# A change to a kernel

A Trainium2 kernel in raw Bass. Each change is traced through the code before it is run; then its result is given, and at the end why.

## The inputs

From the reference program:

~~~python
D_MODEL = 1024
BATCH = 1
SEQ = 512
DEPTH = 2
DEC_BATCH = 8
DEC_SEQ = 8
PAST_LEN = 2048
PAGE_SIZE = 128
N_MIXERS = 2
N_ATTN_LAYERS = (DEPTH + 1) // 2
N_GLA_LAYERS = DEPTH // 2
EPS = 1e-6
WINDOW = 128
HEAD_DIM = 64
N_HEADS = D_MODEL // HEAD_DIM
N_KV_HEADS = 4
GROUP = N_HEADS // N_KV_HEADS
Q_DIM = N_HEADS * HEAD_DIM
KV_DIM = N_KV_HEADS * HEAD_DIM
GLA_HEADS = 4
GLA_DK = D_MODEL // 2
GLA_DV = D_MODEL
GLA_DK_HEAD = GLA_DK // GLA_HEADS
GLA_DV_HEAD = GLA_DV // GLA_HEADS
GLA_GATE_RANK = 16
GLA_GATE_NORMALIZER = 16.0
GLA_CHUNK = 64
GLA_IN_DIM = 2 * GLA_DK + 2 * GLA_DV + GLA_GATE_RANK
D_FF = -(-(8 * D_MODEL) // (3 * 256)) * 256
kernel_name = 'swa_gla_hybrid_decode_step'
_drawn_inputs = setup_inputs
def setup_inputs(seed: int = 0) -> dict:
    key = jax.random.key(seed)
    ks = jax.random.split(key, 18)
    f32 = jnp.float32
    nrm = lambda k, shape, scale: jax.random.normal(k, shape, f32) * scale
    return {
        'x_prompt': nrm(ks[0], (BATCH, SEQ, D_MODEL), 1.0),
        'x_sample': nrm(ks[1], (DEC_BATCH, DEC_SEQ, D_MODEL), 1.0),
        'cache_k': nrm(ks[2], (N_ATTN_LAYERS, DEC_BATCH, WINDOW, N_KV_HEADS, HEAD_DIM), 1.0),
        'cache_v': nrm(ks[3], (N_ATTN_LAYERS, DEC_BATCH, WINDOW, N_KV_HEADS, HEAD_DIM), 1.0),
        'state_gla': nrm(ks[4], (N_GLA_LAYERS, DEC_BATCH, GLA_HEADS, GLA_DK_HEAD, GLA_DV_HEAD), 1.0),
        'norm_mix': 1.0 + nrm(ks[5], (DEPTH, D_MODEL), 0.05),
        'norm_ffn': 1.0 + nrm(ks[6], (DEPTH, D_MODEL), 0.05),
        'norm_final': 1.0 + nrm(ks[7], (D_MODEL,), 0.05),
        'w_attn_in': nrm(ks[8], (N_ATTN_LAYERS, D_MODEL, Q_DIM + 2 * KV_DIM), D_MODEL ** -0.5),
        'w_attn_out': nrm(ks[9], (N_ATTN_LAYERS, Q_DIM, D_MODEL), Q_DIM ** -0.5),
        'attn_sinks': nrm(ks[10], (N_ATTN_LAYERS, N_HEADS), 0.5),
        'w_gla_in': nrm(ks[11], (N_GLA_LAYERS, D_MODEL, GLA_IN_DIM), D_MODEL ** -0.5),
        'w_gla_gate_up': nrm(ks[12], (N_GLA_LAYERS, GLA_GATE_RANK, GLA_DK), GLA_GATE_RANK ** -0.5),
        'b_gla_gate': nrm(ks[13], (N_GLA_LAYERS, GLA_DK), 0.1),
        'gla_out_norm': 1.0 + nrm(ks[14], (N_GLA_LAYERS, GLA_DV_HEAD), 0.05),
        'w_gla_out': nrm(ks[15], (N_GLA_LAYERS, GLA_DV, D_MODEL), GLA_DV ** -0.5),
        'w_ffn_in': nrm(ks[16], (DEPTH, D_MODEL, 2 * D_FF), D_MODEL ** -0.5),
        'w_ffn_out': nrm(ks[17], (DEPTH, D_FF, D_MODEL), D_FF ** -0.5),
    }
def setup_inputs(seed=0):
    import zlib
    import numpy as np
    out = dict(_drawn_inputs(seed))
    spreads = {}
    factors = {}
    for name, (base, spread) in spreads.items():
        noise = np.random.default_rng([zlib.crc32(name.encode()), seed]).standard_normal(out[name].shape)
        drawn = base * np.exp(spread * noise) if base else spread * noise
        out[name] = __import__('jax').numpy.asarray(drawn.astype(out[name].dtype))
    for name, factor in factors.items():
        out[name] = (out[name] * factor).astype(out[name].dtype)
    return out
~~~

## The kernel

This version passes the check below. Parts that the changes do not touch are left out, as marked.

~~~python
from contextlib import ExitStack
import numpy as np
import concourse.bass as bass
from concourse import mybir
F32 = mybir.dt.float32
FR = mybir.dt.float32r
BF16 = mybir.dt.bfloat16
U8 = mybir.dt.uint8
WIDTH = {F32: 4, FR: 4, BF16: 2, U8: 1}
ALU = mybir.AluOpType
ACT = mybir.ActivationFunctionType
P = 128
D = 1024
KC = D // P
NP_TOK = 512
NB, NT = 8, 8
NS_TOK = NB * NT
N = NP_TOK + NS_TOK
H = N // 2
NQB = NP_TOK // P
TT = NQB + 1
WIN = 128
HD = 64
NKV, GRP = 4, 4
# ... lines 25 to 28 left out
FF = 2816
FC = FF // P
RANK = 16
EPS = 1e-6
NEG = -1.0e30
SLOPES = np.exp2(-8.0 * np.arange(1, NKV * GRP + 1, dtype=np.float32) / np.float32(NKV * GRP)).astype(np.float32)
# ... lines 35 to 47 stand in the diff
class Tally:
    def __init__(self, sem, keys):
        self.sem = sem
        self.value = {k: i + 1 for i, k in enumerate(keys)}
# ... lines 52 to 59 left out
class Chain:
    def __init__(self, eng, sem):
        self.eng, self.sem, self.n = eng, sem, 0
    def link(self, ins):
        self.n += 1
        ins.then_inc(self.sem, 1)
        self.eng.wait_ge(self.sem, self.n)
# ... lines 67 to 70 left out
STEPS = attention_steps()
# ... lines 72 to 78 left out
def attention_fills():
# ... lines 80 to 82 left out
    for (kind, m), (early, late) in room.items():
        parts = [(early, i) for i in ((0, 0, 0, 0) if early < 0 else (0, 0, 1, 2))]
        parts += [(late, i) for i in (0, 0, 0, 1)]
        for c, at in enumerate(parts):
            out.setdefault(at, []).append((kind, m, c))
    parts = [(d, i) for d in range(13, ND) for i in (0, 0, 1, 2)] + [(ND, 0)] * 4
    units = [("o", u, part) for u in range(16) for part in range(2)]
    assert len(parts) == len(units)
    for at, unit in zip(parts, units):
        out.setdefault(at, []).append(unit)
    return out
FILLS = attention_fills()
Q_DONE = {unit[1]: at for (at, _), units in FILLS.items() for unit in units if unit[0] == "q" and unit[2] == KC - 1}
O_DONE = {unit[1]: at for at, units in FILLS.items() for unit in units if unit[0] == "o" and unit[2] == 1}
# ... lines 97 to 102 stand in the diff
        out += head_blocks(h)
    return out
def head_blocks(h):
    return [[("q", 1), ("k", 1), ("r", 0), ("r", 1)], [("q", 2), ("k", 2), ("r", 2), ("r", 3)],
# ... lines 107 to 132 left out
def raw(ap):
    return ap.bitcast(F32)
def build(nc, io):
    with ExitStack() as es:
        def sem(name):
            return es.enter_context(nc.semaphore(name))
        arena = es.enter_context(nc.sbuf_tensor("arena", [P, 212800], U8))
        here = [16512]
        def at(name, off, shape, dt=F32):
            return nc.alloc_sbuf_tensor_at(name, shape, dt, offset=off)
# ... lines 143 to 149 left out
        xhi = sb("xhi", [P, KC, N], FR)
        xlo = sb("xlo", [P, KC, N], FR)
        wst = sb("wst", [P, STAGE, 1024])
        whi = sb("whi", [P, RING, 1024], FR)
        wlo = sb("wlo", [P, RING, 1024], FR)
        acc = sb("acc", [P, N])
        rbc = sb("rbc", [P, N])
        sq = sb("sq", [P, N])
        std = sq
        ident = sb("ident", [P, P])
        mean1 = sb("mean1", [P, P])
        gains = sb("gains", [P, 5, KC])
        rcol = sb("rcol", [P, 8])
        scol = sb("scol", [P, 8])
        epsz = sb("epsz", [P, 2])
        epsc, zero = epsz[:, 0:1], epsz[:, 1:2]
# ... lines 166 to 177 left out
        hhi_at = take(FC * N * 4)
        hlo_at = take(FC * N * 4)
        hhi = at("hhi", hhi_at, [P, FC, N], FR)
        hlo = at("hlo", hlo_at, [P, FC, N], FR)
        tail = take(12480)
        assert here[0] <= 229312, here[0]
# ... lines 184 to 189 stand in the diff
        V = at("V", r1 + 23040, [P, TT, 256])
        PTs = at("PTs", r1 + 28160, [P, 8, P])
        bias = at("bias", r2, [P, 16, 256])
        sbias = at("sbias", r2 + 16384, [P, 4, CTX])
# ... lines 194 to 196 left out
        Vc = at("Vc", tail, [P, NB, 256])
        SC0 = at("SC0", tail + 8192, [P, 4, 260])
# ... lines 199 to 201 left out
        VG = at("VG", r1, [P, TT, D])
# ... lines 203 to 211 left out
        S = at("S", r2 + 11776, [P, NCH, DV])
# ... lines 213 to 224 left out
        ps = es.enter_context(nc.psum_tensor("ps", [P, 8, 512], F32))
# ... lines 226 to 232 left out
        arrived = [sem(f"weights_arrived{i}") for i in range(STAGE)]
        zeroed = sem("zero_written")
        hi_split = sem("weights_hi_split")
        act_split = sem("weights_hi_split_by_scalar")
        w_split = sem("weights_split")
        early_hi, early_split = sem("early_weights_hi"), sem("early_weights_split")
        w_used = sem("blocks_done")
        x_new, sq_done, hi_done = sem("x_updated"), sem("squares_done"), sem("x_hi_done")
        acc_done, lo_done = sem("squares_added"), sem("x_lo_done")
        norm_mm, std_done, rbc_done = sem("norm_summed"), sem("rms_done"), sem("inv_rms_done")
        tile_read = Tally(sem("tile_read"), tiles_in_order())
        g_read, u_read = [sem("g_read0"), sem("g_read1")], [sem("u_read0"), sem("u_read1")]
# ... lines 245 to 251 stand in the diff
        pt_done, pt_read, pv_done = sem("probs_turned"), sem("probs_turned_copied"), sem("pv_done")
        o_hi, o_lo = sem("attn_o_hi"), sem("attn_o_lo")
        unit_done, unit_read = sem("out_unit_done"), sem("out_unit_read")
# ... lines 255 to 260 left out
        v_read = Tally(sem("v_tiles_read"), [(part, t) for part in range(3) for t in range(TT)])
        block = es.enter_context(nc.Block())
        def split_of(n):
            return ((w_split, n + 1) if n < EARLY else (early_split, n + 1 - EARLY) if n < O_HALF
                    else (w_split, n + 1 - LATER))
        def pair(b):
            return ps[:, b:b + 2, 0:H]
# ... lines 268 to 272 left out
        def _(sp):
            w = io["w_blocks"]
            sp.dma_start(wst[:, 0, :], w[0]).then_inc(arrived[0], 16)
            for n in range(1, STAGE):
                if n == 2:
                    for c in range(2, KC):
                        sp.dma_start(x[:, c, :], io["x"][:, c, :]).then_inc(s_x[c], 16)
                sp.dma_start(wst[:, n, :], w[n]).then_inc(arrived[n], 16)
                if n == 2:
# ... lines 282 to 284 left out
                    for name, t in consts:
                        sp.dma_start(t[tuple(slice(None) for _ in t.shape)], io[name]).then_inc(s_const, 16)
            for b in range(4):
                r = slice(32 * b, 32 * b + 32)
                r0 = 64 * (b % 2)
                sp.dma_start(bm[r, :, :], io["bm"][r0:r0 + 32, b // 2::2, :]).then_inc(s_rows, 16)
                for gg in range(2):
                    h = slice(2 * gg, 2 * gg + 2)
                    sp.dma_start(sbias[r, h, :], io["sbias"][32 * gg:32 * gg + 32]).then_inc(s_rows, 16)
                    sp.dma_start(sinks[r, h], io["sinks"][32 * gg:32 * gg + 32]).then_inc(s_rows, 16)
            for n in range(STAGE, O_HALF + STAGE):
                sp.wait_ge(*split_of(n - STAGE))
                if n < B_O0:
                    sp.dma_start(wst[:, n % STAGE, :], w[n]).then_inc(arrived[n % STAGE], 16)
                else:
                    m, c0 = B_O0 + (2 * n - 2 * B_O0) % KC, 512 * (n // O_HALF)
                    sp.dma_start(wst[:, n % STAGE, :].rearrange("p (t c) -> p t c", t=2),
                                 w[m:m + 2, :, c0:c0 + 512].rearrange("t p c -> p t c")
                                 ).then_inc(arrived[n % STAGE], 16)
            def load(n, slot):
                sp.wait_ge(w_split, n - (STAGE - 1 + LATER))
                sp.dma_start(wst[:, slot, :], w[n]).then_inc(arrived[slot], 16)
            with sp.Fori(O_HALF // STAGE + 1, NBLK // STAGE) as r:
                for slot in range(STAGE):
# ... lines 309 to 318 stand in the diff
                if own:
                    pool.wait_ge(arrived[slot], 16 * laps)
                    if not first:
                        pool.wait_ge(w_used, n - (RING - 1))
                    nc.gpsimd.tensor_tensor(whi[:, slot % RING, :], wst[:, slot, :], zero[:, :].broadcast_to([P, 1024]),
                                            ALU.add).then_inc(hi_split, 1)
                pool.wait_ge(hi_split if own else act_split, k)
                nc.gpsimd.tensor_tensor(wlo[:, slot % RING, :], wst[:, slot, :], raw(whi[:, slot % RING, :]),
                                        ALU.subtract).then_inc(w_split, 1)
# ... lines 328 to 330 left out
            for n0, n1, own in HI_PARTS:
                k0 = done[own] + 1
                head = range(n0, n1) if n0 < STAGE else ()
                if n0 < STAGE:
                    pool.wait_ge(w_split, n0)
                for n in head:
                    split(n, n % STAGE, n // STAGE + 1, n < RING, own, k0 + n - n0)
                m0 = n0 + len(head)
                laps = (n1 - m0) // STAGE
                if laps:
                    with pool.Fori(0, laps) as r:
                        for j in range(STAGE):
                            n = m0 + j
                            split(r * STAGE + n, n % STAGE, r + (n // STAGE + 1), False, own, r * STAGE + (k0 + n - n0))
# ... lines 345 to 350 stand in the diff
            def three(out, stat, mov, start, stop):
                mm(out, stat[0], mov[0], start=start, stop=False)
                mm(out, stat[0], mov[1], start=False, stop=False)
                return mm(out, stat[1], mov[0], start=False, stop=stop)
            def feature_block(b, slot, src, c0, nch, first, last, fresh=None, part=None):
                lo, hi = part or (0, nch)
                for c in range(lo, hi):
                    if fresh is not None:
                        pe.wait_ge(lo_done, KC * fresh + c + 1)
                    w = slice(c * P, (c + 1) * P)
                    for a in range(2):
                        s = slice(a * H, (a + 1) * H)
                        ins = three(ps[:, b + a, 0:H], (whi[:, slot, w], wlo[:, slot, w]),
                                    (src[0][:, c0 + c, s], src[1][:, c0 + c, s]),
                                    first and c == 0, last and c == nch - 1)
                return ins
            xs, hs = (xhi, xlo), (hhi, hlo)
            def tile(n, b, src, before=None):
                pe.wait_ge(*split_of(n))
                if before is not None:
                    pe.wait_ge(tile_read.sem, tile_read[before])
                feature_block(b, n % RING, src, 0, KC, True, True).then_inc(w_used, 1)
            def norm_sums(k, b, columns):
                if k == 0:
                    pe.wait_ge(s_const, 16 * N_CONST)
                pe.wait_ge(acc_done, KC * (k + 1))
                for a in range(2):
                    ins = mm(ps[:, b + a, 0:H], mean1[:, :], acc[:, a * H:(a + 1) * H], start=True, stop=True)
                if columns:
                    for t in range(TT):
                        m = min(P, N - t * P)
# ... lines 382 to 388 stand in the diff
                    pe.wait_ge(*split_of(n))
                    for c in range(per):
                        k = i * per + c
                        if fresh is not None:
                            pe.wait_ge(lo_done, KC * fresh + k + 1)
                        if k == norm_before:
                            norm_sums(fresh, 0, True)
                        w = slice(c * width, (c + 1) * width)
# ... lines 397 to 403 stand in the diff
            pe.wait_ge(std_done, 1)
            tile(B_K, 0, xs)
            pe.wait_ge(v_read.sem, v_read[0, 0])
# ... lines 407 to 412 left out
            def scores(d):
                if STEPS[d][0] == "p":
                    _, n, j = STEPS[d]
# ... lines 416 to 418 left out
                    for blk in range(2):
                        i = 2 * j + blk
                        k0 = (i - 1) * P if i else 0
                        c0 = 256 * blk + (0 if i else P)
# ... lines 423 to 438 left out
            def turn(d, blk):
                SC = SCs[d % 2]
                pe.wait_ge(pr_done, PARTS_BEFORE[d] + blk + 1)
                bank = score_bank(d, blk)
# ... lines 443 to 455 left out
            def values(d):
                use = o_use(d)
                bank = (2, 7)[use % 2]
# ... lines 459 to 461 left out
                if STEPS[d][0] == "p":
                    _, n, j = STEPS[d]
# ... lines 464 to 526 left out
            for m in range(KC):
# ... lines 528 to 541 left out
                ins.then_inc(*((w_used, 1) if m % 2 else (even_done, 1)))
            def ffn(l):
                k = 2 * l + 1
                pe.wait_ge(*split_of(B_F1[l]))
                pe.wait_ge(x_new, KC * k - 1)
                feature_block(0, B_F1[l] % RING, xs, 0, KC, True, True, fresh=k).then_inc(w_used, 1)
                norm_sums(k, 4, False)
                pe.wait_ge(*split_of(B_F1[l] + 1))
                pe.wait_ge(x_new, KC * k)
                feature_block(2, (B_F1[l] + 1) % RING, xs, 0, KC, True, True).then_inc(w_used, 1)
                with pe.Fori(1, FC) as f:
                    for u in range(2):
                        pe.wait_ge(w_split, f * 2 + (B_F1[l] + u + 1 - LATER))
                        pe.wait_ge([g_read, u_read][u][l], f)
                        feature_block(2 * u, (B_F1[l] + u) % RING, xs, 0, KC, True, True).then_inc(w_used, 1)
                def down(m, odd, first):
                    if first:
                        pe.wait_ge([g_read, u_read][odd][l], FC)
                    else:
                        pe.wait_ge(d_mul[l], m - 1)
                    for j, nch in enumerate((8, 8, 6)):
                        n = m * 3 + (B_F2[l] + j)
                        pe.wait_ge(w_split, n + (1 - LATER))
                        if first and not odd and j == 0:
                            pe.wait_ge(h_lo[l], FC - 1)
                        if first and not odd and j == 2:
                            pe.wait_ge(h_lo[l], FC)
                        feature_block(2 * odd, (B_F2[l] + 3 * odd + j) % RING, hs, 8 * j, nch, j == 0,
# ... lines 570 to 585 stand in the diff
                if h == 0:
                    pe.wait_ge(s_glac, 16 * N_GLAC)
                else:
                    pe.wait_ge(gv.sem, gv["on", h - 2] if h > 1 else gv["z", 0])
                for a in range(2):
                    ins = mm(ps[:, 4 + a, 0:H], wup[:, h, :], gd[0:RANK, a * H:(a + 1) * H], start=True, stop=True)
                ins.then_inc(gp.sem, gp.one("z", h))
            def scores_and_keys(h):
# ... lines 594 to 598 left out
                for t in range(NQB):
                    ts = slice(t * P, (t + 1) * P)
                    ins = mm(ps[:, 6, ts], k1[:, ts], q1[:, ts], start=True, stop=True)
                ins.then_inc(gp.sem, gp.one("at", h))
                mm(ps[0:NS_TOK, 7, 0:NS_TOK], k1[:, NP_TOK:N], q1[:, NP_TOK:N], start=True,
                   stop=True).then_inc(gp.sem, gp.one("ats", h))
                for t in range(NQB):
                    ts = slice(t * P, (t + 1) * P)
# ... lines 607 to 665 left out
            def project_out(m, c0, c1):
# ... lines 667 to 671 left out
                if c1 == KC:
                    ins.then_inc(w_used, 1)
# ... lines 674 to 697 left out
            project_out(1, 4, 6)
            for m in range(2):
                project_out(m, 6, KC)
            for m in range(2, KC):
# ... lines 702 to 708 stand in the diff
            tt, ts, stt = nc.vector.tensor_tensor, nc.vector.tensor_scalar, nc.vector.scalar_tensor_tensor
            def at_chunk(m):
                return m if isinstance(m, int) else bass.ds(m, 1)
            def chunk(t, m):
                return t[:, m, :] if isinstance(m, int) else t[:, bass.ds(m, 1), :]
            def gain(k, m):
                return gains[:, k, m:m + 1] if isinstance(m, int) else gains[:, k, bass.ds(m, 1)]
            def prepare(k, m, first=False):
                if k < 4:
                    dve.wait_ge(hi_done, m + (KC * k + 1))
                    stt(chunk(xlo, m), chunk(x, m), gain(k, m), raw(chunk(xhi, m)), ALU.mult,
                        ALU.subtract).then_inc(lo_done, 1)
                dve.wait_ge(sq_done, m + (KC * k + 1))
                if first:
                    if k:
                        dve.wait_ge(norm_mm, k)
                    nc.vector.tensor_copy(acc[:, :], sq[:, :]).then_inc(acc_done, 1)
                else:
                    dve.wait_ge(acc_done, m + KC * k)
                    tt(acc[:, :], acc[:, :], sq[:, :], ALU.add).then_inc(acc_done, 1)
            def inv_rms(k, columns):
                dve.wait_ge(std_done, k + 1)
                ins = nc.vector.reciprocal(rbc[:, :], std[:, :])
                if columns:
                    nc.vector.reciprocal(rcol[:, 0:NQB], scol[:, 0:NQB])
# ... lines 734 to 744 stand in the diff
                ins = (tt(dst, pair(b), halves(rbc), ALU.mult) if scale is None else
                       stt(dst, pair(b), scale, halves(rbc), ALU.mult, ALU.mult))
                ins.then_inc(tile_read.sem, tile_read.one(*key))
            dve.wait_ge(arrived[0], 16)
            chain.link(nc.vector.tensor_copy(whi[:, 0, :], wst[:, 0, :]))
            tt(wlo[:, 0, :], wst[:, 0, :], raw(whi[:, 0, :]), ALU.subtract).then_inc(w_split, 1)
            dve.wait_ge(s_gain, 16)
            for m in range(KC):
                dve.wait_ge(s_x[m], 16)
# ... lines 754 to 760 stand in the diff
                ins = ts(full, full, -1.0, None, ALU.mult)
            chain.link(ins)
            def early(n):
                dve.wait_ge(early_hi, n + 1 - EARLY)
                tt(wlo[:, n % RING, :], wst[:, n % STAGE, :], raw(whi[:, n % RING, :]),
                   ALU.subtract).then_inc(early_split, 1)
# ... lines 767 to 775 left out
            def biased(d):
                SC, par = SCs[d % 2], d % 2
                banks = 3 + 2 * par
                if d >= 2:
                    dve.wait_ge(pt_done, PARTS_BEFORE[d - 1])
                if STEPS[d][0] == "p":
                    _, n, j = STEPS[d]
# ... lines 783 to 785 left out
                    for blk in range(2):
                        c0 = 0 if 2 * j + blk else P
# ... lines 788 to 803 left out
            def probs(d, blk):
# ... lines 805 to 808 left out
                if STEPS[d][0] == "p":
                    c0 = 0 if 2 * STEPS[d][2] + blk else P
# ... lines 811 to 829 left out
            def sample_views(t, bank):
                gg, bh = divmod(t, 2)
                src = ps[:, bank, 0:P].rearrange("p (b j k) -> p j b k", b=4, j=GRP)
                tok = slice(NP_TOK + 32 * bh, NP_TOK + 32 * bh + 32)
                return src, [o[:, GRP * gg:GRP * (gg + 1), tok].rearrange("p j (b k) -> p j b k", b=4)
                             for o in (hhi, hlo)]
            def o_low(d):
                use = o_use(d)
                bank = (2, 7)[use % 2]
# ... lines 839 to 871 left out
            def add_projection(k, m):
                tt(cols(x, m), pair(2 * (m % 2)), cols(x, m), ALU.add).then_inc(x_new, 1)
                prepare(k, m, m == 0)
            for m in range(KC):
                dve.wait_ge(*((w_used, O_HALF + m // 2 + 1) if m % 2 else (even_done, m // 2 + 1)))
                tt(cols(x, m), pair(O_BANK[m % 3]), cols(x, m), ALU.add).then_inc(x_new, 1)
# ... lines 878 to 880 left out
            def ffn(l):
                k = 2 * l + 1
                inv_rms(k, False)
                def hidden(f, first):
                    dve.wait_ge(w_used, f * 2 + (B_F1[l] + 1))
                    if not first:
                        dve.wait_ge(silu_done[l], f)
                    tt(halves(gs), pair(0), halves(rbc), ALU.mult).then_inc(g_read[l], 1)
                    dve.wait_ge(w_used, f * 2 + (B_F1[l] + 2))
                    dve.wait_ge(silu_done[l], f + 1)
                    tt(halves(h32), pair(2), halves(sg), ALU.mult).then_inc(u_read[l], 1)
                    dve.wait_ge(h_hi[l], f + 1)
                    tt(chunk(hlo, f), h32[:, :], raw(chunk(hhi, f)), ALU.subtract).then_inc(h_lo[l], 1)
                hidden(0, True)
                with dve.Fori(1, FC) as f:
                    hidden(f, False)
                def down(m, odd, first):
                    dve.wait_ge(w_used, m * 3 + (B_F2[l] + 3))
                    tt(halves(gs), pair(2 * odd), halves(rbc), ALU.mult).then_inc(d_mul[l], 1)
                    dve.wait_ge(d_mul[l], m + 1)
                    tt(chunk(x, m), gs[:, :], chunk(x, m), ALU.add).then_inc(x_new, 1)
# ... lines 902 to 919 stand in the diff
            chain.link(nc.vector.tensor_copy(scanm[:, :], q2[:, :]))
            def prompt_view(t):
                return t[:, 0:NP_TOK].rearrange("p (c k) -> p c k", k=CH)
# ... lines 923 to 926 left out
            def gates(h):
# ... lines 928 to 930 left out
                ts(halves(t1), pair(4), bgate[:, h:h + 1], None, ALU.add).then_inc(gv.sem, gv.one("z", h))
            def decay(h):
                dve.wait_ge(ga.sem, ga["ln", h])
                stt(t1[:, :], t1[:, :], 0.0, t2[:, :], ALU.min, ALU.subtract).then_inc(gv.sem, gv.one("la", h))
                dve.wait_ge(gv.sem, gv["la", h])
                nc.vector.tensor_tensor_scan(bb[:, h % 2, :], scanm[:, :], t1[:, :], 0.0, ALU.mult,
                                             ALU.add).then_inc(gv.sem, gv.one("scan", h))
            def decayed(h):
# ... lines 939 to 948 left out
                tt(q1[:, :], q1[:, :], QK[:, 2 * h, :], ALU.mult).then_inc(gv.sem, gv.one("q1", h))
                dve.wait_ge(ga.sem, ga["e2", h])
                tt(k1[:, :], k1[:, :], QK[:, 2 * h + 1, :], ALU.mult).then_inc(gv.sem, gv.one("k1", h))
# ... lines 952 to 988 left out
                dve.wait_ge(gp.sem, gp["at", h])
# ... lines 990 to 1062 left out
                        if nxt:
                            carried(h + 1)
            turned_outputs(GH - 1)
            for m in range(KC):
# ... lines 1067 to 1075 stand in the diff
            fn = nc.scalar.activation
            def chunk(t, m):
                return t[:, m, :] if isinstance(m, int) else t[:, bass.ds(m, 1), :]
            def gain(k, m):
                return gains[:, k, m:m + 1] if isinstance(m, int) else gains[:, k, bass.ds(m, 1)]
            def prepare(k, m, first=False):
                if k:
                    act.wait_ge(x_new, m + (KC * (k - 1) + 1))
                if k < 4:
                    fn(chunk(xhi, m), chunk(x, m), ACT.Copy, scale=gain(k, m)).then_inc(hi_done, 1)
                if k or not first:
                    act.wait_ge(acc_done, m + KC * k)
                fn(sq[:, :] if isinstance(m, int) else sq[:, :].unsqueeze(1), chunk(x, m),
                   ACT.Square).then_inc(sq_done, 1)
            def rms(k, b, columns):
                act.wait_ge(norm_mm, k + 1)
                ins = fn(halves(std), pair(b), ACT.Sqrt, bias=epsc[:, :])
                if columns:
                    fn(scol[:, 0:NQB], ps[:, 2, 0:2 * NQB].rearrange("p (t e) -> p t e", e=2)[:, :, 0], ACT.Sqrt,
                       bias=epsc[:, :])
                    ins = fn(scol[0:NS_TOK, NQB:TT], ps[0:NS_TOK, 2, 2 * NQB:2 * NQB + 1], ACT.Sqrt,
                             bias=epsc[0:NS_TOK, :])
                ins.then_inc(std_done, 1)
            def early(n):
                act.wait_ge(arrived[n % STAGE], 16 * (n // STAGE + 1))
                act.wait_ge(w_used, n - (RING - 1))
                fn(whi[:, n % RING, :], wst[:, n % STAGE, :], ACT.Copy).then_inc(early_hi, 1)
            act.dma_start(gains[:, :, :], io["gains"]).then_inc(s_gain, 16)
            for c in range(2):
                act.dma_start(x[:, c, :], io["x"][:, c, :]).then_inc(s_x[c], 16)
# ... lines 1106 to 1125 left out
            def exps(d, blk):
# ... lines 1127 to 1129 left out
                c0 = P if STEPS[d][0] == "p" and 2 * STEPS[d][2] + blk == 0 else 0
# ... lines 1131 to 1147 left out
            def o_high(d):
                use = o_use(d)
                bank = (2, 7)[use % 2]
# ... lines 1151 to 1154 left out
                else:
                    gg, bh = divmod(STEPS[d][1], 2)
                    src = ps[:, bank, 0:P].rearrange("p (b j k) -> p j b k", b=4, j=GRP)
                    tok = slice(NP_TOK + 32 * bh, NP_TOK + 32 * bh + 32)
# ... lines 1159 to 1185 left out
            def ffn(l):
                k = 2 * l + 1
                rms(k, 4, False)
                def hidden(f, first):
# ... lines 1190 to 1192 left out
                    fn(sg[:, :], gs[:, :], ACT.Silu).then_inc(silu_done[l], 1)
                    act.wait_ge(u_read[l], f + 1)
                    fn(chunk(hhi, f), h32[:, :] if isinstance(f, int) else h32[:, :].unsqueeze(1),
                       ACT.Copy).then_inc(h_hi[l], 1)
                n0 = B_F1[l] + 2
                def split(j, r=0):
                    n = n0 + j
                    act.wait_ge(arrived[n % STAGE], (r + (n // STAGE + 1)) * 16)
                    act.wait_ge(w_used, r * STAGE + (n - (RING - 1)))
                    fn(whi[:, n % RING, :], wst[:, n % STAGE, :], ACT.Copy).then_inc(act_split, 1)
# ... lines 1203 to 1206 left out
                with act.Fori(1, FC // 2) as r:
                    for f in range(2):
                        split(2 * f, r)
                        hidden(r * 2 + f, False)
                        split(2 * f + 1, r)
# ... lines 1212 to 1218 stand in the diff
            for dst, name in ((q1[:, 0:NQB * P], "cm"), (k1[0:NS_TOK, 0:NS_TOK], "cms"), (q2[:, :], "scanm"),
                              (eye8[:, :, :], "eye8")):
                act.dma_start(dst, io[name]).then_inc(s_glac, 16)
            act.dma_start(S0[:, :, :], io["s0"][0]).then_inc(s_s0in, 16)
            rms(2, 0, True)
            def log_term(h):
                act.wait_ge(gv.sem, gv["z", h])
                fn(t2[:, :], t1[:, :], ACT.Abs).then_inc(ga.sem, ga.one("abs", h))
                act.wait_ge(ga.sem, ga["abs", h])
                fn(t2[:, :], t2[:, :], ACT.Exp, scale=-1.0).then_inc(ga.sem, ga.one("exp", h))
                act.wait_ge(ga.sem, ga["exp", h])
                fn(t2[:, :], t2[:, :], ACT.Ln, bias=1.0).then_inc(ga.sem, ga.one("ln", h))
            def decays(h):
# ... lines 1232 to 1235 left out
                fn(q1[:, :], t1[:, :], ACT.Exp, scale=g).then_inc(ga.sem, ga.one("e1", h))
                fn(k1[:, :], t1[:, :], ACT.Exp, scale=-g).then_inc(ga.sem, ga.one("e2", h))
                act.wait_ge(gv.sem, gv["d2", h])
                fn(k2[:, :], t2[:, :], ACT.Exp, scale=g).then_inc(ga.sem, ga.one("ek", h))
# ... lines 1240 to 1242 left out
            def decay_in(h):
# ... lines 1244 to 1246 left out
                fn(q2[:, :], bb[:, h % 2, :], ACT.Exp, scale=1.0 / 16.0).then_inc(ga.sem, ga.one("e3", h))
# ... lines 1248 to 1262 left out
            def outputs(h):
# ... lines 1264 to 1274 left out
                ins.then_inc(ga.sem, ga.one("sq", h))
                act.wait_ge(ga.sem, ga["sq", h])
                fn(ss[:, 1, 0:NQB], ss[:, 0, 0:NQB], ACT.Sqrt, scale=1.0 / DV, bias=epsc[:, :])
                fn(ss[0:NS_TOK, 1, NQB:TT], ss[0:NS_TOK, 0, NQB:TT], ACT.Sqrt, scale=1.0 / DV,
                   bias=epsc[0:NS_TOK, :]).then_inc(ga.sem, ga.one("rt", h))
            for h in range(GH):
                ahead = head_blocks(h)
                nxt = h + 1 < GH
                for j in range(4):
                    if j < len(ahead) and ahead[j][0] == "r":
                        act.wait_ge(tile_read.sem, tile_read[ahead[j]])
                        fn(silr[:, ahead[j][1], :], rz[:, :], ACT.Silu).then_inc(silr_done, 1)
                    if j == 0:
                        if h:
                            act.wait_ge(gv.sem, gv["v", h - 1])
                            act.dma_start(io["s_sample"][h - 1], S0[:, :, :]).then_inc(s_s0out, 16)
# ... lines 1291 to 1293 left out
                    if j == 1:
                        if h:
                            act.wait_ge(s_s0out, 16 * h)
                            act.dma_start(S0[:, :, :], io["s0"][h]).then_inc(s_s0in, 16)
                        turned_keys(h)
                    if j == 2:
# ... lines 1300 to 1302 left out
                        act.dma_start(io["s_prompt"][h], S[:, NCH - 1, :]).then_inc(s_sp, 16)
# ... lines 1304 to 1309 left out
            act.dma_start(io["s_sample"][GH - 1], S0[:, :, :]).then_inc(s_s0out, 16)
            for m in range(KC):
                prepare(3, m, m == 0)
# ... lines 1313 to 1319 stand in the diff
    t["epsc"] = np.full((P, 1), EPS, f)
    t["mean1"] = np.full((P, P), 1.0 / D, f)
    t["ident"] = np.eye(P, dtype=f)
# ... lines 1323 to 1325 left out
    t["bias"] = np.stack([np.where(ok, -SLOPES[h] * dist.astype(f), f(NEG)).astype(f) for h in heads], 1)
    rows = np.arange(P)
    gg, j, tok = rows // 32 % 2, rows // 8 % 4, rows % 8
    dist = tok[:, None] + WIN - np.arange(CTX)[None]
# ... lines 1330 to 1346 left out
def weight_blocks(w_attn_in, w_attn_out, w_gla_in, w_gla_out, w_ffn_in, w_ffn_out):
    out = []
    def add(a):
# ... lines 1350 to 1380 left out
def kernel(x_prompt, x_sample, cache_k, cache_v, state_gla, norm_mix, norm_ffn, norm_final,
# ... lines 1382 to 1407 left out
    io = {k: nc.dram_tensor(k + "_in", v.shape, mybir.dt.from_np(v.dtype), kind="ExternalInput").ap()
# ... lines 1409 to 1412 left out
    for k, shape in outs.items():
        io[k] = nc.dram_tensor(k + "_out", shape, F32, kind="ExternalOutput").ap()
# ... lines 1415 to 1427 left out
~~~

## The check

Each version is built for the chip and then run in the instruction-level simulator with its race detector on. The run must end, and the outputs must be finite and agree with the reference within bounds. A version can fail by a data race, a semaphore race, a deadlock, NaN or inf, wrong values, a read of memory that it has not written, or a refusal by the build. The simulator fills memory that was never written with NaN and refuses most reads of bytes that still belong to an earlier tile.

## Change 1, to the kernel above

~~~diff
--- before.py
+++ after.py
@@ -35,13 +35,16 @@
 B_V0, B_K, B_Q, B_O0 = 0, 2, 4, 12
 B_F1 = [20, 121]
 B_F2 = [64, 165]
+B_LAST = 186
 B_VG, B_GATE, B_VG2, B_HEAD, B_O1 = 88, 92, 93, 97, 113
 NBLK = 189
 YS = 320
 EARLY, O_HALF = B_Q, B_O0 + 4
+V_BANK, VG_BANK = (3, 4, 5, 6, 7), (4, 5, 6, 7, 3)
 HI_PARTS = [(1, EARLY, True), (O_HALF, B_F2[0] + 24, False),
-            (B_F2[0] + 24, B_F1[1] + 2, True), (B_F1[1] + 2, NBLK, False)]
+            (B_F2[0] + 24, B_F1[1] + 2, True), (B_F1[1] + 2, NBLK - 1, False)]
 LATER = O_HALF - EARLY
+LAST_OWN = sum(n1 - n0 for n0, n1, own in HI_PARTS if not own) + 1
 STAGE = 4
 RING = 2
 N_CONST, N_ROWS, N_ATTC, N_GLAC = 8, 20, 3, 4
@@ -97,6 +100,9 @@
 SPLIT_AT = {6 + i: 2 * i - 1 for i in range(10)}
 O_BANK = (4, 2, 0)
 LATE_SPLIT_AT = {16: ND - 1, 17: ND}
+COLS = [(c * P, min(P, H - c * P)) for c in range(-(-H // P))]
+BY_POOL = (5, 6)
+BY_VECTOR = [m for m in range(KC) if m not in BY_POOL]
 def tiles_in_order():
     out = [("K", 0), ("K", 1)] + [("Q", n) for n in range(8)] + [("gate", 0), ("q", 0), ("k", 0)]
     for h in range(GH):
@@ -184,6 +190,7 @@
         gs = at("gs", tail, [P, N])
         sg = at("sg", tail + 2304, [P, N])
         h32 = at("h32", tail + 4608, [P, N])
+        diags = [at("diag0", tail + 2304, [P, len(COLS), P]), at("diag1", tail + 4608, [P, len(COLS), P])]
         r1, r2 = hhi_at + KC * N * 4, hlo_at + KC * N * 4
         QT = at("QT", r1, [P, 8, N])
         KT = at("KT", r1 + 18432, [P, 2, N])
@@ -245,7 +252,11 @@
         silu_done = [sem("silu_done0"), sem("silu_done1")]
         h_hi, h_lo = [sem("h_hi0"), sem("h_hi1")], [sem("h_lo0"), sem("h_lo1")]
         d_mul = [sem("down_scaled0"), sem("down_scaled1")]
-        y_done, s_y = sem("y_done"), sem("y_stored")
+        y_done, y_pool, s_y = sem("y_done"), sem("y_done_by_pool"), sem("y_stored")
+        last_split, last_half = sem("last_block_split"), sem("last_tile_half_done")
+        last_read, sq_last = sem("last_tile_read"), sem("last_squares_done")
+        tok_sums, tok_std, diag_done = sem("token_sums_done"), sem("token_rms_done"), sem("diagonal_done")
+        rb_done, rb_copied, x_gained = sem("inv_rms_spread"), sem("inv_rms_copied"), sem("x_gained")
         v_chain, a_chain = sem("vector_chain"), sem("scalar_chain")
         s_ktx = sem("new_keys_placed")
         sc_done, sm_done, ex_done, pr_done = sem("scores_done"), sem("scores_biased"), sem("exp_done"), sem("probs_done")
@@ -309,10 +320,13 @@
                     load(r * STAGE + slot, slot)
             for n in range(NBLK // STAGE * STAGE, NBLK):
                 load(n, n % STAGE)
-            for c in range(KC):
-                sp.wait_ge(y_done, c + 1)
-                sp.dma_start(io["y"][:, c, :], x[:, c, :]).then_inc(s_y, 16)
-            sp.wait_ge(s_y, 16 * KC)
+            for m in range(KC):
+                sp.wait_ge(y_done, m + 1)
+                sp.dma_start(io["y"][:, m, 0:H], x[:, m, 0:H]).then_inc(s_y, 16)
+            for i, m in enumerate(BY_VECTOR):
+                sp.wait_ge(y_done, KC + i + 1)
+                sp.dma_start(io["y"][:, m, H:N], x[:, m, H:N]).then_inc(s_y, 16)
+            sp.wait_ge(s_y, 16 * 2 * KC)
         @block.gpsimd
         def _(pool):
             def split(n, slot, laps, first, own, k):
@@ -345,6 +359,10 @@
                 for n in range(m0 + laps * STAGE, n1):
                     split(n, n % STAGE, n // STAGE + 1, False, own, k0 + n - n0)
                 done[own] += n1 - n0
+            pool.wait_ge(rb_copied, 1)
+            for i, m in enumerate(BY_POOL):
+                pool.wait_ge(x_gained, i + 1)
+                nc.gpsimd.tensor_tensor(x[:, m, H:N], x[:, m, H:N], rbc[:, 0:H], ALU.mult).then_inc(y_pool, 1)
         @block.tensor
         def _(pe):
             mm = nc.tensor.matmul
@@ -382,7 +400,7 @@
                         ins = mm(ps[0:m, 2, 2 * t:2 * t + 2], acc[:, t * P:t * P + m], mean1[:, 0:2],
                                  start=True, stop=True)
                 ins.then_inc(norm_mm, 1)
-            def v_blocks(n0, nblk, width, fresh=None, norm_before=None):
+            def v_blocks(n0, nblk, width, fresh=None, norm_before=None, banks=V_BANK):
                 per = KC // nblk
                 for i in range(nblk):
                     n = n0 + i
@@ -397,7 +415,9 @@
                         for t in range(TT):
                             m = min(P, N - t * P)
                             tok = slice(t * P, t * P + m)
-                            ins = three(ps[0:m, 3 + t, 0:width], (xhi[:, k, tok], xlo[:, k, tok]),
+                            if k == 0 and fresh == 2 and banks[t] == 3:
+                                pe.wait_ge(d_mul[0], KC)
+                            ins = three(ps[0:m, banks[t], 0:width], (xhi[:, k, tok], xlo[:, k, tok]),
                                         (whi[:, n % RING, w], wlo[:, n % RING, w]), k == 0, k == KC - 1)
                     ins.then_inc(w_used, 1)
             v_blocks(B_V0, 2, 256, fresh=0, norm_before=KC - 1)
@@ -570,16 +590,54 @@
                                       j == 2).then_inc(w_used, 1)
                 for m in range(2):
                     down(m, m, True)
-                with pe.Fori(1, KC // 2) as r:
+                with pe.Fori(1, KC // 2 - l) as r:
                     for odd in range(2):
                         down(r * 2 + odd, odd, False)
+                if l:
+                    down(KC - 2, 0, False)
+                    last_down()
+            def token_sums(a, src, first):
+                for c, (t0, m) in enumerate(COLS):
+                    ins = mm(ps[0:m, 4 + a, 2 * c:2 * c + 2], src[:, a * H + t0:a * H + t0 + m], mean1[:, 0:2],
+                             start=first and c == 0, stop=not first, skip_group_check=True)
+                return ins
+            def spread(a):
+                pe.wait_ge(diag_done, a + 1)
+                for c, (t0, m) in enumerate(COLS):
+                    ins = mm(ps[:, 6 + a, t0:t0 + m], mean1[0:m, :], diags[a][0:m, c, 0:m], start=True, stop=True)
+                ins.then_inc(rb_done, 1)
+            def last_sums(a):
+                pe.wait_ge(sq_last, a + 1)
+                token_sums(a, sq, False).then_inc(tok_sums, 1)
+            def last_down():
+                pe.wait_ge(d_mul[1], KC - 2)
+                pe.wait_ge(*split_of(B_LAST))
+                feature_block(2, B_LAST % RING, hs, 0, KC, True, False).then_inc(w_used, 1)
+                pe.wait_ge(acc_done, KC * 5 - 1)
+                for a in range(2):
+                    token_sums(a, acc, True)
+                pe.wait_ge(*split_of(B_LAST + 1))
+                for a in range(2):
+                    s = slice(a * H, (a + 1) * H)
+                    for c in range(KC, FC):
+                        n, w = B_LAST + c // KC, slice(c % KC * P, (c % KC + 1) * P)
+                        if a == 0 and c == 2 * KC:
+                            pe.wait_ge(last_split, 1)
+                        ins = three(ps[:, 2 + a, 0:H], (whi[:, n % RING, w], wlo[:, n % RING, w]),
+                                    (hhi[:, c, s], hlo[:, c, s]), False, c == FC - 1)
+                        if a == 1 and c == KC + 5:
+                            last_sums(0)
+                        if a == 1 and c == KC + 10:
+                            spread(0)
+                    ins.then_inc(last_half, 1)
+                last_sums(1)
+                spread(1)
             ffn(0)
-            pe.wait_ge(x_new, 16)
-            v_blocks(B_VG, 4, 512, fresh=2, norm_before=6)
+            v_blocks(B_VG, 4, 512, fresh=2, norm_before=6, banks=VG_BANK)
             pe.wait_ge(std_done, 3)
             tile(B_GATE, 0, xs)
             pe.wait_ge(v_read.sem, v_read[1, TT - 1])
-            v_blocks(B_VG2, 4, 512)
+            v_blocks(B_VG2, 4, 512, banks=VG_BANK)
             tile(B_HEAD, 0, xs, before=("gate", 0))
             pe.wait_ge(v_read.sem, v_read[2, TT - 1])
             def gate_pre(h):
@@ -702,7 +760,6 @@
                 pe.wait_ge(x_new, 2 * KC + m - 1)
                 tile(B_O1 + m, 2 * (m % 2), hs)
             ffn(1)
-            norm_sums(4, 4, False)
         @block.vector
         def _(dve):
             chain = Chain(dve, v_chain)
@@ -734,11 +791,11 @@
                     ins = nc.vector.reciprocal(rcol[0:NS_TOK, NQB:TT], scol[0:NS_TOK, NQB:TT])
                 ins.then_inc(rbc_done, 1)
                 dve.wait_ge(rbc_done, k + 1)
-            def read_values(part, last_block, dst, c0, width):
+            def read_values(part, last_block, dst, c0, width, banks):
                 dve.wait_ge(w_used, last_block + 1)
                 for t in range(TT):
                     m = min(P, N - t * P)
-                    ts(dst[0:m, t, c0:c0 + width], ps[0:m, 3 + t, 0:width], rcol[0:m, t:t + 1], None,
+                    ts(dst[0:m, t, c0:c0 + width], ps[0:m, banks[t], 0:width], rcol[0:m, t:t + 1], None,
                        ALU.mult).then_inc(v_read.sem, v_read.one(part, t))
             def read_tile(key, n, b, dst, scale=None):
                 dve.wait_ge(w_used, n + 1)
@@ -754,7 +811,7 @@
                 prepare(0, m, m == 0)
             dve.wait_ge(s_const, 16 * N_CONST)
             inv_rms(0, True)
-            read_values(0, B_V0 + 1, V, 0, 256)
+            read_values(0, B_V0 + 1, V, 0, 256, V_BANK)
             dve.wait_ge(s_rows, 16 * N_ROWS)
             for t in (sinkp, sinks):
                 full = t[tuple(slice(None) for _ in t.shape)]
@@ -902,18 +959,20 @@
                     prepare(k + 1, m, first and not odd)
                 for m in range(2):
                     down(m, m, True)
-                with dve.Fori(1, KC // 2) as r:
+                with dve.Fori(1, KC // 2 - l) as r:
                     for odd in range(2):
                         down(r * 2 + odd, odd, False)
+                if l:
+                    down(KC - 2, 0, False)
             ffn(0)
             chain.link(nc.vector.memset(AT[:, :, :], 0.0))
             inv_rms(2, True)
-            read_values(1, B_GATE - 1, VG, 0, 512)
+            read_values(1, B_GATE - 1, VG, 0, 512, VG_BANK)
             dve.wait_ge(w_used, B_GATE + 1)
             tt(gd[0:RANK, :].rearrange("p (a n) -> p a n", a=2), ps[0:RANK, 0:2, 0:H],
                rbc[0:RANK, :].rearrange("p (a n) -> p a n", a=2),
                ALU.mult).then_inc(tile_read.sem, tile_read.one("gate", 0))
-            read_values(2, B_HEAD - 1, VG, 512, 512)
+            read_values(2, B_HEAD - 1, VG, 512, 512, VG_BANK)
             dve.wait_ge(s_glac, 16 * N_GLAC)
             nc.vector.tensor_copy(cm[:, :], q1[:, 0:NQB * P])
             nc.vector.tensor_copy(cms[:, :], k1[0:NS_TOK, 0:NS_TOK])
@@ -1067,9 +1126,43 @@
                 dve.wait_ge(w_used, B_O1 + m + 1)
                 add_projection(3, m)
             ffn(1)
-            inv_rms(4, False)
-            for m in range(KC):
-                stt(x[:, m, :], x[:, m, :], gains[:, 4, m:m + 1], rbc[:, :], ALU.mult, ALU.mult).then_inc(y_done, 1)
+            def last_tile(a):
+                s = slice(a * H, (a + 1) * H)
+                dve.wait_ge(last_half, a + 1)
+                tt(gs[:, s], ps[:, 2 + a, 0:H], rbc[:, s], ALU.mult).then_inc(last_read, 1)
+                dve.wait_ge(last_read, a + 1)
+                chain.link(tt(x[:, KC - 1, s], gs[:, s], x[:, KC - 1, s], ALU.add))
+                tt(sq[:, s], x[:, KC - 1, s], x[:, KC - 1, s], ALU.mult).then_inc(sq_last, 1)
+            def diagonal(a):
+                dve.wait_ge(tok_std, a + 1)
+                col = 4 * a
+                nc.vector.reciprocal(rcol[:, col:col + 2], scol[:, col:col + 2])
+                chain.link(nc.vector.reciprocal(rcol[0:COLS[2][1], col + 2:col + 3],
+                                                scol[0:COLS[2][1], col + 2:col + 3]))
+                for c, (_, m) in enumerate(COLS):
+                    ins = ts(diags[a][0:m, c, 0:m], ident[0:m, 0:m], rcol[0:m, col + c:col + c + 1], float(D),
+                             ALU.mult, ALU.mult)
+                ins.then_inc(diag_done, 1)
+            def scaled(a, m):
+                s = slice(a * H, (a + 1) * H)
+                stt(x[:, m, s], x[:, m, s], gains[:, 4, m:m + 1], ps[:, 6 + a, 0:H], ALU.mult, ALU.mult
+                    ).then_inc(y_done, 1)
+            n = NBLK - 1
+            dve.wait_ge(act_split, LAST_OWN)
+            tt(wlo[:, n % RING, :], wst[:, n % STAGE, :], raw(whi[:, n % RING, :]), ALU.subtract).then_inc(last_split, 1)
+            last_tile(0)
+            diagonal(0)
+            dve.wait_ge(rb_done, 1)
+            for m in range(4):
+                scaled(0, m)
+            last_tile(1)
+            for m in range(4, 7):
+                scaled(0, m)
+            diagonal(1)
+            scaled(0, 7)
+            dve.wait_ge(rb_done, 2)
+            for m in BY_VECTOR:
+                scaled(1, m)
         @block.scalar
         def _(act):
             chain = Chain(act, a_chain)
@@ -1212,7 +1305,8 @@
                 for m in range(KC):
                     for j in range(3 if m < KC - 1 else 1):
                         split(2 * FC + 3 * m + j)
-                    prepare(k + 1, m, m == 0)
+                    if m < KC - l:
+                        prepare(k + 1, m, m == 0)
             act.wait_ge(s_out, 16 * 5)
             ffn(0)
             act.wait_ge(x_new, 2 * KC)
@@ -1313,7 +1407,20 @@
             act.wait_ge(s_s0out, 16 * GH)
             act.wait_ge(s_sp, 16 * GH)
             ffn(1)
-            rms(4, 4, False)
+            act.wait_ge(sq_done, KC * 5 - 1)
+            for i, m in enumerate(BY_POOL):
+                fn(x[:, m, H:N], x[:, m, H:N], ACT.Copy, scale=gains[:, 4, m:m + 1]).then_inc(x_gained, 1)
+            for a in range(2):
+                act.wait_ge(tok_sums, a + 1)
+                fn(scol[:, 4 * a:4 * a + 2], ps[:, 4 + a, 0:4:2], ACT.Sqrt, bias=epsc[:, :])
+                fn(scol[0:COLS[2][1], 4 * a + 2:4 * a + 3], ps[0:COLS[2][1], 4 + a, 4:5], ACT.Sqrt,
+                   bias=epsc[0:COLS[2][1], :]).then_inc(tok_std, 1)
+            act.wait_ge(rb_done, 2)
+            act.wait_ge(last_read, 1)
+            fn(rbc[:, 0:H], ps[:, 7, 0:H], ACT.Copy).then_inc(rb_copied, 1)
+            for i, m in enumerate(BY_POOL):
+                act.wait_ge(y_pool, i + 1)
+                act.dma_start(io["y"][:, m, H:N], x[:, m, H:N]).then_inc(s_y, 16)
 def tables():
     f = np.float32
     t = {}
~~~

### Trace

1. Diff inventory.
   - Constants: `B_LAST = 186`, `V_BANK`/`VG_BANK`, the last `HI_PARTS` ends at 188, `LAST_OWN`. `COLS` with H=288 is (0,128),(128,128),(256,32).
   - `diags` alias `sg` and `h32`.
   - New semaphores.
   - SP stores y in halves; Pool multiplies the second halves of chunks 5 and 6.
   - `v_blocks` takes banks; the x_new wait goes.
   - PE: `last_down`, banks 2-7; `norm_sums(4)` goes.
   - DVE: `read_values` banks, `last_tile`, `diagonal`, `scaled`.
   - ACT: no eighth `prepare`, gains, token rms, copy of bank 7, two DMAs.

2. Does the block 188 split still line up? Non-own blocks on Pool are 16..87 (72) and 123..187 (65), so `LAST_OWN` = 138. ACT in ffn(1) starts at n0=123, and for m=7 `split(2 * FC + 3 * m + j)` is split(65), block 188, its 66th. 72+66=138. Pool's last part has 65 blocks: 16 laps of 4, then n=187 in stage slot 3. Agrees.

3. Could block 188 overwrite live weights? ACT waits `w_used` ≥ 187 before writing whi slot 0; the last w_used of `last_down` comes from block 186 and makes 187. DVE writes wlo slot 0 only after act_split 138, which carries that wait and the arrival of stage slot 0. SP's load(188) needs block 184 split. PE reads chunks 8-15 from 187 (slot 1) after `split_of(187)`, and 16-21 from 188 after `last_split`. Nothing later waits for w_used 188 or 189. Closed.

4. The shortened loops with l=1: Fori(1,3) covers m=2..5, then down(6). PE waits d_mul 5 for m=6. DVE waits w_used 186, blocks 183-185. `last_down` waits d_mul 6: m=5, the last reader of banks 2 and 3. Parity of slots: 183 and 165 are both odd. ACT prepares m=0..6, so sq_done and acc_done end at 39 = `KC * 5 - 1`, the values waited for.

5. Early V blocks for the second layer. At k=0, PE waits lo_done 17, then writes banks 4,5,6,7 and, before bank 3, `pe.wait_ge(d_mul[0], KC)`. Banks 4 and 5 held norm 1, read by ACT before DVE could scale any down tile. Bank 3's last reader is m=7, d_mul 8. At k=6 the norm sums write banks 0, 1, 2, after that same wait, so m=6's and m=7's reads are done. For xhi and xlo, lo_done per chunk, which follows hi_done, still covers the reads without the removed x_new wait. `read_values` uses the same tuple. The next bank users follow v_read for the last t. Closed.

6. Accumulation in bank 4+a. The c=0 matmul of acc has start, and the Trainium skill's PSUM page has it clear the written bits of the whole bank on the quadrants written; with m=128 that is all four. c=1 and c=2 then overwrite columns 2-3 and 4-5. The sq pass adds to all three. acc holds chunks 0..6 and sq chunk 7, so the mean is complete. Meanwhile banks 2 and 3 keep their open groups: no other start touches them until column c=21 stops.

7. Order of the tail, as a possible cycle. PE half 0 raises last_half 1; DVE `last_tile(0)` raises sq_last 1; PE, at c=13 of half 1, sums and raises tok_sums 1; ACT takes the root, tok_std 1; DVE `diagonal(0)`; PE at c=18 spreads, rb_done 1; DVE scales chunks 0-3, then needs last_half 2, which PE raises without further DVE input. Second round: sq_last 2, tok_sums 2, tok_std 2, diag_done 2, rb_done 2. ACT's gain copies precede its tok_sums wait and need only sq_done. last_split is issued by DVE before `last_tile(0)`. No cycle.

8. Values. The diagonal is rcol·1024; `mean1[0:m, :]` contributes 1/1024 over m rows, so bank 6+a holds the inverse rms on every partition. Per-column starts clear bits, not data, and none of these accumulates. The ACT reads `ps[:, 4 + a, 0:4:2]` and `[0:32, 4:5]` are all written. rcol columns 0-2 and 4-6 fit 8. Each diagonal portion read by PE is written by `diagonal`.

9. Aliases. `diag0` takes 1536 of sg's 2304 bytes, `diag1` likewise in h32. sg was last read by DVE; h32 was last read by DVE and by ACT's copy, whose h_hi DVE awaited. `sq` shares std, whose reciprocal ran long before. PE reads sq half 0 and DVE writes half 1, disjoint. ACT's write to `rbc[:, 0:H]` follows last_read 1, the last reader of that half; `last_tile(1)` reads the other half. Closed.

10. Chunks 5 and 6, second half: ACT gains them in place after its own squares, Pool multiplies after x_gained and rb_copied, and ACT stores after y_pool. DVE touches only their first halves. Pool's operands are all SBUF, as required. Stores: 8+6 from SP, 2 from ACT, 16·16 = 256, the SP total. y_done order is 0..7, then 0,1,2,3,4,7, matching SP.

11. Bank 7 after rb_done 2: ACT `fn(rbc[:, 0:H], ps[:, 7, 0:H], ACT.Copy)` and DVE `scaled(1, m)` both read it. Does anything order them? Both wait only for rb_done 2; last_read 1 is older. They are unordered. The PSUM page counts ScalarE and VectorE reads of one bank and quadrant at once as a collision on hardware. For the stated check, neither access writes, so no data ordering is broken; whether its detector counts two reads as a bank conflict is not shown. This one stays open.

12. Legality elsewhere: `scaled` has one PSUM input; DVE and ACT outputs are in SBUF; matmul outputs stay in one bank. In-order pairs on DVE with a true dependence have a chain or last_read wait.

13. Weighing: counts, banks, values and progress close. The riskiest new access is the unordered pair of reads of bank 7; their producer is closed by `act.wait_ge(rb_done, 2)` and the matching DVE wait. If the check treats reads against reads as a conflict, a race is the first failure; otherwise a pass is expected.

Verdict before the run: it passes the check (chance of passing: 72 in 100).

### Result

The version failed with a data race.

~~~text
PsumBankConflict: PSUM bank conflict (core 0): Activation READ(ps) and the earlier DVE READ(ps) both use PSUM bank 7, partitions 0-31, and nothing orders them: the earlier instruction is DVE instruction #837 and engine Activation is only synchronized with DVE instructions through #830.
Prior Instruction I-6925 : DVE TensorScalarPtr out=[dt.float32@x_49_set+4320:[[4608, 128], [1, 288]]] in=[dt.float32@x_49_set+4320:[[4608, 128], [1, 288]], dt.float32@gains_60_set+39:[[40, 128], [1, 1]], dt.float32@ps_set+3584:[[4096, 128], [1, 288]]] op0=AluOpType.mult reverse0=False op1=AluOpType.mult reverse1=False apply_transpose=False is_tensor_scalar_addr=False is_scalar_tensor_tensor=True is_tensor_tensor_scan=False negate_second_output=False  update:S[y_done]++1
Current Instruction I-7936 : ACT Activation wait:S[last_tile_read]>=1 out=[dt.float32@rbc_56_set:[[576, 128], [1, 288]]] in=[dt.float32@ps_set+3584:[[4096, 128], [1, 288]], 0, 1, 0] func=ActivationFunctionType.Copy  update:S[inv_rms_copied]++1
~~~

## Trying a fix

Step 11 found it. DVE READ #837, which raises `y_done`, is the first `scaled(1, m)`; Activation READ is the copy that raises `rb_copied`, "inv_rms_copied". Both use bank 7 after `rb_done` 2, with DVE known only through #830. The repair tried here orders DVE's reads after the copy.

~~~diff
--- before.py
+++ after.py
@@ -1162,4 +1162,5 @@
             scaled(0, 7)
             dve.wait_ge(rb_done, 2)
+            dve.wait_ge(rb_copied, 1)
             for m in BY_VECTOR:
                 scaled(1, m)
~~~

The copy's completion now precedes every `scaled(1, m)`, so bank 7 has one reader at a time. The copy needs only `rb_done` 2 and `last_read` 1, both reached without those DVE instructions, so no cycle forms. `rb_copied` rises once, and both Pool and DVE wait for 1 without changing it. Banks 4 and 5 are read only by ACT here, and bank 6 only by DVE. The remaining risk is a fault in Pool's products or the last stores, hidden until now. Chance of passing: 90 in 100.

The patched version passed the check.

The run confirms that ordering the two readers cures the fault; the patched version was not run on a chip. It gives up the overlap of ACT's copy with DVE's last six products. ACT could instead wait for `y_done` 14, which would hold back Pool's two products. The try calls #837 "the first `scaled(1, m)`": x offset 4320 = 7·576 + 288 makes it `scaled(1, 7)`, the last of the six.

## Why change 1 failed

The Trainium skill's PSUM page decides the case: ScalarE and VectorE may not use one bank and quadrant at once, even for two reads, and overlapping reads raise `PSUM_COLLISION` with mostly wrong data. Before the change ACT alone read the norm sums in PSUM, and DVE read `std` and `rbc` in SBUF after `std_done`. This kernel on a chip: not run.

The trace in hindsight. The forecast before the run of change 1 was wrong. Step 11 found the exact pair and cited the rule, but left it open after arguing that "neither access writes, so no data ordering is broken". A bank conflict needs no write, so the rule that the step cited already marked the pair as a fault, and the forecast should have been a failure.

Step 13 was right that the pair is unordered and that a race would be the first failure if reads conflict. Its error was the weighing: the two waits order PE before each reader and do not order the readers, yet the verdict favoured a pass.

The counts in steps 2, 4 and 10 hold on recounting: 138, `d_mul` 6 and 256.

To carry over. When a change lets ScalarE and VectorE both access PSUM, for reads as well as writes, check that a wait orders the two accesses themselves or that they use different banks or different 32-partition quadrants. A shared wait on the matmul that wrote the bank orders neither engine against the other.
